# A change to a kernel

A Trainium2 kernel in raw Bass. Each change is traced through the code before it is run; then its result is given, and at the end why.

## The inputs

From the reference program:

~~~python
D_MODEL = 1024
BATCH = 1
SEQ = 1024
DEPTH = 1
D_LRU = 1024
LRU_HEADS = 16
LRU_BW = D_LRU // LRU_HEADS
RG_C = 8.0
CONV_K = 4
D_SSD = 1024
SSD_HEAD_DIM = 64
SSD_HEADS = D_SSD // SSD_HEAD_DIM
SSD_GROUPS = 4
SSD_STATE = 128
SSD_CHUNK = 128
SSD_CONV_DIM = D_SSD + 2 * SSD_GROUPS * SSD_STATE
D_MIX = D_LRU + D_SSD
IN_COLS = 2 * D_LRU + D_SSD + SSD_CONV_DIM + SSD_HEADS
MOE_GROUPS = 4
EXPERTS_PER_GROUP = 8
N_EXPERTS = MOE_GROUPS * EXPERTS_PER_GROUP
TOP_K = 2
D_EXPERT = 512
MOE_BLOCK = 128
EPS = 1e-6
kernel_name = "hybrid_rglru_ssd_hmoe_trunk"
~~~

The reference program's inputs, by name, type and shape:

~~~text
x: float32 [1, 1024, 1024]
norm_mix: float32 [1, 1024]
w_in: float32 [1, 1024, 5136]
lru_conv_w: float32 [1, 4, 1024]
lru_conv_b: float32 [1, 1024]
lru_wa: float32 [1, 16, 64, 64]
lru_ba: float32 [1, 16, 64]
lru_wx: float32 [1, 16, 64, 64]
lru_bx: float32 [1, 16, 64]
lru_lambda: float32 [1, 1024]
lru_norm: float32 [1, 1024]
ssd_conv_w: float32 [1, 4, 2048]
ssd_conv_b: float32 [1, 2048]
ssd_dt_bias: float32 [1, 16]
ssd_a_log: float32 [1, 16]
ssd_d: float32 [1, 16]
ssd_norm: float32 [1, 1024]
w_out: float32 [1, 2048, 1024]
norm_ffn: float32 [1, 1024]
w_coarse: float32 [1, 1024, 4]
b_coarse: float32 [1, 4]
w_fine: float32 [1, 4, 1024, 8]
b_fine: float32 [1, 4, 8]
w_gate: float32 [1, 32, 1024, 512]
w_up: float32 [1, 32, 1024, 512]
w_down: float32 [1, 32, 512, 1024]
final_norm: float32 [1024]
~~~

## The kernel

This version passes the check below. Parts that the changes do not touch are left out, as marked.

~~~python
from contextlib import ExitStack
import numpy as np
import concourse.bass as bass
from concourse import mybir
F32 = mybir.dt.float32
F32R = mybir.dt.float32r
I32 = mybir.dt.int32
ALU = mybir.AluOpType
ACT = mybir.ActivationFunctionType
AX_X = mybir.AxisListType.X
P = 128
D = 1024
SEQ = 1024
KT = D // P
TT = SEQ // P
NH = 16
HD = 64
NG = 4
CONV_K = 4
MG, EG = 4, 8
NE = MG * EG
DE = 512
EPS = 1e-6
DT_COL = 5 * D
GR = KT * P // 2
RAW, SPL = 4, 2
LRU_ORDER = [6, 0, 1, 2, 3, 4, 5, 7]
TILES = [("dt", 0)] + [("xbc", j) for j in range(2 * KT)]
Z_LAST = KT - 2
for _i in range(KT):
    TILES += [(_n, _i) for _n in ("zug" if _i < Z_LAST else "ugz")]
AT = {tile: 2 * n for n, tile in enumerate(TILES)}
N_GR = 2 * len(TILES)
W_ORDER = [q * KT + k for q in range(2) for k in LRU_ORDER]
W_ORDER += [n + q * KT for n in range(2 * KT, 3 * KT) for q in range(2)]
N_W = 4 * KT
NR = MG + NE
MAX_OVER = 15
NBLK = NE + MAX_OVER
NS_BLK = NE - 1
CH = KT + DE // P
KD = DE // P
# ... lines 43 to 49 stand in the diff
    PV[_n] = sum(PV_SIZES[m] for m in list(PV_SIZES)[:list(PV_SIZES).index(_n)])
NPV = sum(PV_SIZES.values())
class Steps:
    def __init__(self, eng, sem):
        self.eng, self.sem, self.done, self.turn = eng, sem, 0, None
    def link(self, ins):
        ins.then_inc(self.sem, 1)
        self.done += 1
        self.eng.wait_ge(self.sem, self.done if self.turn is None else self.turn + self.done)
    def begin(self, i, per):
        self.turn, self.first, self.per = i * per, self.done, per
    def end(self, trips):
        assert self.done - self.first == self.per, (self.done - self.first, self.per)
        self.turn, self.done = None, self.first + trips * self.per
def link(eng, ins, sem, value):
    ins.then_inc(sem, 1)
    eng.wait_ge(sem, value)
def wait(eng, sem, value):
    if not (isinstance(value, int) and value <= 0):
        eng.wait_ge(sem, value)
def overflow_blocks(eng, n_over, body):
    def some(lo, hi):
        with eng.Fori(lo, hi) as o:
            with eng.If(n_over > o):
                body(o)
    some(0, 3)
    with eng.If(n_over > 3):
        some(3, MAX_OVER)
def build(nc, a):
    with ExitStack() as ctx:
        def sb(name, shape, dt=F32):
            return ctx.enter_context(nc.sbuf_tensor(name, shape, dt))
        def sem(name):
            return ctx.enter_context(nc.semaphore(name))
        def dram(name, shape):
            return nc.dram_tensor(name, shape, F32).ap()
        acs_d, ea_d = dram("acs_d", [TT, NH, P]), dram("ea_d", [TT, NH, P])
        z_d, hr_d = dram("z_d", [KT, P, SEQ]), dram("hr_d", [KT, P, SEQ])
        h2_d, y_d = dram("h2_d", [SEQ, D]), dram("y_d", [2 * SEQ, D])
        x2_d, wts_d = dram("x2_d", [SEQ, D]), dram("wts_d", [2 * SEQ, 1])
        ps = ctx.enter_context(nc.psum_tensor("ps", [P, 8, 512], F32))
        def pair(b):
            return ps[:, b:b + 2, :].rearrange("p b n -> p (b n)")
# ... lines 93 to 99 stand in the diff
        tri = sb("tri", [P, P])
        tab_i = sb("tab_i", [P, 2, NBLK], I32)
        over = sb("over", [P, 18])
        over_i = sb("over_i", [P, 18], I32)
        wts = sb("wts", [P, 2, TT])
        pad = sb("pad", [P, 4])
        row_w, tab_o, idx_f = sb("row_w", [P, 2]), sb("tab_o", [P, 16], I32), sb("idx_f", [P, 4], I32)
        idx_t = sb("idx_t", [P, TT], I32)
        idx_g, idx_s = sb("idx_g", [P, 2], I32), sb("idx_s", [P, 1], I32)
        mixer = ExitStack()
        def hold(stack, name, shape, dt=F32):
            return stack.enter_context(nc.sbuf_tensor(name, shape, dt))
        XBX = hold(mixer, "XBX", [P, KT, SEQ])
        XBB = hold(mixer, "XBB", [P, KT, SEQ])
        XH = hold(mixer, "XH", [P, KT, SEQ], F32R)
        XL = hold(mixer, "XL", [P, KT, SEQ], F32R)
        T = hold(mixer, "T", [P, 8 * D])
# ... lines 117 to 123 stand in the diff
                n = int(np.prod(dims))
                assert at + n <= tile.shape[1], (at, dims)
                t = tile[:, at:at + n]
                if len(dims) == 2:
                    return t.rearrange("p (a b) -> p a b", b=dims[1])
                if len(dims) == 3:
                    return t.rearrange("p (a b c) -> p a b c", b=dims[1], c=dims[2])
                return t
            return area
        area = area_of(T)
        xall = T[:, :].rearrange("p (t n) -> p t n", n=D)
        STATE, XW, XDT = (area(1024 * k, D) for k in range(3))
        BT, SM = area(3072, NG, P), area(3584, NG, P)
        LQ = [area(4096 + 1024 * q, KT, P) for q in range(2)]
        EAB, ACCL = area(6144, KT, P), area(7168, D)
        HRT = [area(1024 * s, D) for s in (0, 1, 3, 2, 4, 5, 6, 7)]
# ... lines 140 to 146 stand in the diff
        JUNK = raw[:, 0:2, :].rearrange("p a n -> p (a n)")
        xn = [XBB[:, k, :] for k in range(3)]
        DG, junk = XBB[:, 3, :], XBB[:, 4, :]
        NS = TT * NH
        sv = {n: XBB[:, 5, 136 * k:136 * (k + 1)] for k, n in
              enumerate(["v", "nab", "e", "s", "s2", "p", "out"])}
        hrow = XBB[:, 5, 960:960 + 2 * NH].rearrange("p (a b) -> p a b", b=NH)
        EA, VR, ACS = (XBB[0:NH, q, :] for q in (4, 6, 7))
        second = ExitStack()
        hold(second, "over_x", [P, KT, SEQ])
        YLH = hold(second, "YLH", [P, KT, SEQ], F32R)
        YSH = hold(second, "YSH", [P, KT, SEQ], F32R)
        YSL = hold(second, "YSL", [P, KT, SEQ], F32R)
        YLT = hold(second, "YLT", [P, KT, SEQ], F32R)
        YLL = [YLT[:, s, :] for s in (0, 1, 3, 2, 4, 5, 6, 7)]
        second.close()
        third = ExitStack()
        hold(third, "over_x2", [P, KT, SEQ])
        LW = hold(third, "LW", [P, 2, KT, 512], F32R)
        third.close()
        iota, rowid1 = cst[:, 0:P], cst[:, P:P + 16]
        falling, above = cst[:, P + 16:P + 24], cst[:, P + 24:2 * P + 24]
        X2 = sb("X2", [P, TT, D])
        ring_dn = sb("ring_dn", [P, KD, D])
        split_b = sb("split_b", [P, 4, D], F32R)
        XB, YB, SGH = sb("XB", [P, D]), sb("YB", [P, D]), sb("SGH", [P, 2 * DE])
        SG, HID = SGH[:, 0:DE], SGH[:, DE:2 * DE]
        XTH, XTL = sb("XTH", [P, D], F32R), sb("XTL", [P, D], F32R)
        HTH, HTL = sb("HTH", [P, DE], F32R), sb("HTL", [P, DE], F32R)
        split_a = sb("split_a", [P, 2, D], F32R)
        late = sb("late", [P, 8, D])
# ... lines 178 to 184 stand in the diff
        WH, WL = parts[0::2], parts[1::2]
        wr = stay[:, 2048:2048 + KT * NR].rearrange("p (k n) -> p k n", n=NR)
        LG = stay[:, 2336:2336 + TT * NR].rearrange("p (t n) -> p t n", n=NR)
        nrow = stay[:, 2624:2624 + 2 * D + NR]
        def sems(*names):
            return [sem(n) for n in names]
        const_in, more_in, late_in = sems("const_in", "more_in", "late_in")
        x_in = [sem(f"x_in{t}") for t in range(TT)]
        act_step, dve_step, pool_step = sems("act_step", "dve_step", "pool_step")
        par_done, ones_ready, dg_ready, nm_mm = sems(
            "par_done", "ones_ready", "dg_ready", "nm_mm")
        dev_ready, xn_ready, xt_ready, xh_ready, xl_ready = sems(
            "dev_ready", "xn_ready", "xt_ready", "xh_ready", "xl_ready")
        vr_ready, vt_mm, acs_mm, row_mm, sp_arg, sp_exp, dt_ready, scr_out = sems(
            "vr_ready", "vt_mm", "acs_mm", "row_mm", "sp_arg", "sp_exp", "dt_ready", "scr_out")
        g_in = [sem(f"g_in{k}") for k in range(RAW)]
        g_lo, g_used = sems("g_lo", "g_used")
        tap_x, cv_x, silu_x = sems("tap_x", "cv_x", "silu_x")
        z_act, z_out, tap_u, u_ready, wblk_in, gt_mm, gate_act = sems(
            "z_act", "z_out", "tap_u", "u_ready", "wblk_in", "gt_mm", "gate_act")
# ... lines 205 to 209 left out
        xp_mm, ts_mm, st_mm, yo_mm, y_mm = sems("xp_mm", "ts_mm", "st_mm", "yo_mm", "y_mm")
        xw_ready, xdt_ready, bt_ready, sm_ready, diff_ready, e_ready, m_ready = sems(
            "xw_ready", "xdt_ready", "bt_ready", "sm_ready", "diff_ready", "e_ready",
            "m_ready")
        yo_used, st_upd, xd_ready, yt_done, comb = sems(
            "yo_used", "st_upd", "xd_ready", "yt_done", "comb")
# ... lines 216 to 224 left out
        def tiles_of(region):
            at = [0]
            def tile(*dims):
                n = int(np.prod(dims))
                t = region[:, at[0]:at[0] + n]
                at[0] += n
                assert at[0] <= region.shape[1]
                if len(dims) == 2:
                    return t.rearrange("p (a b) -> p a b", b=dims[1])
                if len(dims) == 3:
                    return t.rearrange("p (a b c) -> p a b c", b=dims[1], c=dims[2])
                return t
            return tile
        tile = tiles_of(stay[:, 1024:2048])
# ... lines 239 to 272 left out
        FSQ, ROW_X, ROW_Y = late[:, 6, :], XBS[0], XBS[1]
        ORDER = [0, 1, TT, 2, 3, 4, 5, 6, 7]
        BY_PE = (2, 4, 6)
        PE_BANK = {2: 2, 4: 0, 6: 2}
        ON_DVE = [t for t in ORDER if t not in BY_PE]
        x2_out, x2_from = z_out, 16 * (TT - 1)
# ... lines 279 to 285 left out
        def param(name, i):
            return pv[:, PV[name] + i:PV[name] + i + 1]
        def xb(j):
            return XBX[:, j, :] if j < KT else XBB[:, j - KT, :]
        def chunk_of(c):
            return slice(c * P, (c + 1) * P)
        s3 = lambda t, n=P: t.rearrange("p (a n) -> p a n", n=n)
        x_bank = lambda i: 2 if i >= Z_LAST else 2 * (i % 2)
        y_bank = lambda i: 0 if i >= Z_LAST else 2 - 2 * (i % 2)
        first_next = 2 * (2 * KT + 2)
        @block.sync
        def _(sp):
# ... lines 298 to 313 left out
            sp.dma_start(pv[:, :], a["pv"]).then_inc(const_in, 16)
# ... lines 315 to 324 left out
            def blocks(i):
                sp.dma_start(wblk, a["wblk"][i]).then_inc(wblk_in, 16)
# ... lines 327 to 332 left out
            for at in range(first_next):
                after(at)
                if at == 13:
                    sp.wait_ge(sp_exp, 5)
                    for rows, to in ((ACS, acs_d), (EA, ea_d)):
                        sp.dma_start(to.rearrange("c r l -> r c l"),
                                     rows.rearrange("r (c l) -> r c l", l=P)
# ... lines 340 to 344 left out
            def factors(c):
                if c >= 2:
                    sp.wait_ge(comb, c - 1)
                for q in range(2):
                    sp.dma_start(EAB[HD * q:HD * (q + 1)].rearrange("p j l -> p (j l)"),
                                 ea_d[c, KT * q:KT * (q + 1), :].rearrange("j l -> (j l)")
                                 .partition_broadcast(HD)).then_inc(ea_in, 16)
            for i in range(KT):
                if i >= 1:
# ... lines 354 to 356 left out
                    sp.wait_ge(gt_mm, 2 * i)
# ... lines 358 to 362 left out
                if i < Z_LAST:
                    sp.wait_ge(z_act, i + 1)
                    sp.dma_start(z_d[i], TI).then_inc(z_out, 16)
                after(at + 1)
                if i >= 1:
                    sp.wait_ge(lru_g, i)
                    sp.dma_start(hr_d[i - 1], HRR[(i - 1) % 2]).then_inc(hr_out, 16)
                for n in range(2, 6):
                    after(at + n)
                if i >= Z_LAST:
                    sp.wait_ge(z_act, i + 1)
                    sp.dma_start(z_d[i], TI).then_inc(z_out, 16)
# ... lines 375 to 388 left out
            sp.wait_ge(z_out, 16 * 7)
# ... lines 390 to 477 left out
        def _(pe):
            def granule_mms(at, bank, halves, ks=range(KT // 2)):
                q, w = at % 2, at % SPL
                pe.wait_ge(g_lo, at + 1)
                for k in ks:
                    col = slice(k * P, (k + 1) * P)
                    kk = q * (KT // 2) + k
                    for n, (wp, x) in enumerate(((GH, XH), (GH, XL), (GL, XH))):
                        for h in halves:
                            mm = pe.matmul(ps[:, bank + h, :], wp[:, w, col],
# ... lines 488 to 491 left out
            def project(tile, bank):
                for q in range(2):
                    granule_mms(AT[tile] + q, bank, (0, 1)).then_inc(g_used, 1)
            def keep_warm(count, bank):
                for _ in range(count):
                    pe.matmul(ps[:, bank, 0:P], ones[:, :], ones[:, :], start=True, stop=True)
# ... lines 498 to 521 left out
            for j in range(2 * KT):
# ... lines 523 to 525 left out
                if j == 0:
                    pe.wait_ge(vr_ready, 1)
                    for c in range(TT):
                        mm = pe.transpose(ps[:, 4, c * NH:(c + 1) * NH], VR[:, chunk_of(c)],
                                          ident[0:NH, 0:NH])
# ... lines 531 to 537 left out
                elif j == 3:
                    pe.wait_ge(sp_arg, 3)
                    for c in range(TT):
                        mm = pe.transpose(ps[0:NH, 6 + c // 4, (c % 4) * P:(c % 4 + 1) * P],
                                          colv[:, 0, c, :], ident[:, :])
                    mm.then_inc(row_mm, 1)
            def turn_chunk(c):
# ... lines 545 to 548 left out
                else:
                    pe.wait_ge(gate_act, 2 * c)
                    if c <= Z_LAST:
                        pe.wait_ge(yt_done, c)
                    else:
                        pe.wait_ge(z_act, c)
                for k in range(KT):
                    mm = pe.transpose(ps[:, 4 + k // 4, (k % 4) * P:(k % 4 + 1) * P],
                                      XBX[:, k, chunk_of(c)], ident[:, :])
                mm.then_inc(xp_mm, 1)
                if c < TT - 1:
                    for g in range(NG):
                        pe.transpose(ps[:, 6, g * P:(g + 1) * P], XBB[:, g, chunk_of(c)],
                                     ident[:, :])
                for g in range(NG):
                    mm = pe.matmul(ps[:, 7, g * P:(g + 1) * P], XBB[:, g, chunk_of(c)],
                                   XBB[:, NG + g, chunk_of(c)], start=True, stop=True)
                mm.then_inc(ts_mm, 1)
# ... lines 567 to 572 stand in the diff
                    for g in range(NG):
                        mm = pe.matmul(ps[:, 4 + g // 2, (g % 2) * 256:(g % 2 + 1) * 256],
# ... lines 575 to 599 stand in the diff
                    for q in range(2):
                        mm = pe.matmul(ps[HD * q:HD * (q + 1), bank + j // 4,
                                          (j % 4) * P:(j % 4 + 1) * P],
                                       XDT[:, (2 * j + q) * HD:(2 * j + q + 1) * HD],
                                       LQ[q][:, j, :], start=True, stop=True)
                mm.then_inc(y_mm, 1)
            for i in range(Z_LAST):
                if i == 0:
                    pe.wait_ge(cv_x, 15)
                else:
                    pe.wait_ge(gate_act, 2 * i)
                project(("z", i), x_bank(i))
                turn_chunk(i)
                if i == 0:
                    pe.wait_ge(cv_x, 16)
                else:
                    pe.wait_ge(g_act, i)
                project(("u", i), y_bank(i))
# ... lines 618 to 621 left out
                pe.wait_ge(st_upd, i + 1)
                diagonal(i, 4)
            for i in range(Z_LAST, KT):
                if i == 0:
                    pe.wait_ge(cv_x, 16)
                wait(pe, gate_act, 2 * i)
                project(("u", i), y_bank(i))
                turn_chunk(i)
                wait(pe, g_act, i)
                wait(pe, yt_done, i)
# ... lines 632 to 634 left out
                if i < KT - 1:
                    pe.wait_ge(st_upd, i + 1)
# ... lines 637 to 639 left out
            def product(y, w, t, bank, at, first, last):
                cols = slice(t * P, (t + 1) * P)
                for m, (yp, wp) in enumerate(((y[0], w[0]), (y[0], w[1]), (y[1], w[0]))):
                    mm = pe.matmul(ps[:, bank, :], yp[:, cols], wp,
# ... lines 644 to 646 left out
            def sums(acc, bank):
                for t in range(TT):
                    mm = pe.matmul(ps[:, bank, t:t + 1], acc[:, t * P:(t + 1) * P],
                                   ones[:, 0:1], start=True, stop=True)
                mm.then_inc(ss_mm, 1)
            for n in range(3 * KT):
# ... lines 653 to 662 left out
                if n == 0:
                    pe.wait_ge(gate_act, 16)
# ... lines 665 to 698 left out
            def turn_x2(t, half):
                if half == 0:
                    wait(pe, x2t0, t)
                else:
                    pe.wait_ge(x2_done, t + 1)
                    wait(pe, x2t1, t)
# ... lines 705 to 709 left out
            def logits(t, half):
                if half == 0:
                    pe.wait_ge(x2t0, t + 1)
                    wait(pe, lg_done, t - 1)
# ... lines 714 to 720 left out
            def ranks(t):
                pe.wait_ge(rk_in, t + 1)
                if t < TT - 1:
                    wait(pe, ab_in, t)
# ... lines 725 to 787 left out
            def split_product(bank, hi, lo, k, at, slot, last):
                pe.wait_ge(lo_made, at + 1)
                rows = slice(k * P, (k + 1) * P)
                for n, (x, w) in enumerate(((hi, WH), (hi, WL), (lo, WH))):
                    for h in range(2):
                        mm = pe.matmul(ps[:, bank + h, :], x[:, rows],
# ... lines 794 to 796 left out
            def gate_up(b, at, slot, ks=range(KT)):
                pe.wait_ge(xt_lo, b + 1)
                wait(pe, hid_ready, b)
                for n, k in enumerate(ks):
                    split_product(0, XTH, XTL, k, at + n, slot + n, k == KT - 1)
            def down(b, at, slot):
                pe.wait_ge(ht_lo, b + 1)
                wait(pe, yb_act, b)
# ... lines 805 to 842 left out
            def token_sum(t):
                n, bank = BY_PE.index(t), PE_BANK[t]
# ... lines 845 to 848 left out
                for h in range(2):
                    cols = slice(h * 512, (h + 1) * 512)
                    pe.matmul(ps[:, bank + h, :], ident[:, :], X2[:, t, cols], start=True,
                              stop=False)
                    for k in range(2):
                        mm = pe.matmul(ps[:, bank + h, :], DIAG[:, 2 * n + k, :],
# ... lines 855 to 859 left out
        def _(act):
# ... lines 861 to 863 left out
            def squares(t):
# ... lines 865 to 867 left out
                act.activation(stat[:, 1, t:t + 1], stat[:, 0, t:t + 1], ACT.Sqrt,
                               bias=eps[:, 0:1], scale=1.0 / D).then_inc(dev_ready, 1)
            def upper(t):
                act.wait_ge(xt_ready, t + 1)
                act.activation(XH[:, :, t * P:(t + 1) * P], s3(pair(2 * (t % 2))), ACT.Copy
# ... lines 873 to 879 left out
            link(act, act.activation(VR, pair(4)[0:NH, :], ACT.Copy), vr_ready, 1)
            act.wait_ge(more_in, 32)
            st.link(act.activation(hrow[:, 1, :], hrow[:, 1, :], ACT.Exp))
            def conv_tile(j):
                act.wait_ge(g_used, AT["xbc", j] + 2)
                link(act, act.activation(xb(j), pair(2 * (j % 2)), ACT.Identity,
                                         bias=param("ssd_cb", j),
                                         scale=param("ssd_cw", 48 + j)), tap_x, j + 1)
# ... lines 888 to 895 left out
            link(act, act.activation(colv[:, 2, :, :].rearrange("p c h -> p (c h)"),
                                     sv["p"][:, 0:NS], ACT.Exp), sp_exp, 2)
            act.activation(decb.rearrange("p c h -> p (c h)"), ps[:, 5, NS:2 * NS],
# ... lines 899 to 901 left out
            act.activation(EA, pair(6)[0:NH, :], ACT.Exp).then_inc(sp_exp, 1)
            link(act, act.activation(ACS, pair(6)[0:NH, :], ACT.Copy), sp_exp, 5)
            for j in range(4, KT):
                conv_tile(j)
            act.wait_ge(scr_out, 32)
            act.wait_ge(dt_ready, 1)
            for j in range(KT, 2 * KT):
                conv_tile(j)
            def z_tile(i, bank, scans):
                act.wait_ge(g_used, AT["z", i] + 2)
                wait(act, lru_done, scans)
                act.activation(TI, pair(bank), ACT.Silu).then_inc(z_act, 1)
            def square_lru(i):
                act.wait_ge(lru_g, i + 1)
                act.activation(AA, HRR[i % 2], ACT.Square).then_inc(sq_l, 1)
            def decay_exp(c):
                for q in range(2):
                    act.wait_ge(diff_ready, 2 * c + q + 1)
                    st.link(act.activation(LQ[q], LQ[q], ACT.Relu, scale=-1.0))
                    act.activation(LQ[q], LQ[q], ACT.Exp, scale=-1.0).then_inc(e_ready, 1)
# ... lines 922 to 934 stand in the diff
                st.link(act.activation(TR, TR, ACT.Tanh, bias=prep[:, 3, one],
                                       scale=prep[:, 3, one]))
                link(act, act.activation(A2, AA, ACT.Square), a2_act, i + 1)
                act.wait_ge(m2_ready, i + 1)
                act.activation(A2, A2, ACT.Sqrt, bias=eps[:, 1:2]).then_inc(sq_act, 1)
                act.wait_ge(g_used, AT["g", i] + 2)
                act.activation(TR, pair(x_bank(i)), ACT.Gelu_apprx_tanh).then_inc(g_act, 1)
            def weigh_lru(p):
                k = LRU_ORDER[p]
                if k < KT - 2:
                    act.wait_ge(hrt_in[p], 16)
                else:
                    act.wait_ge(lru_g, k + 1)
                if p == 0:
                    act.wait_ge(yo_mm, 7)
                act.activation(YLH[:, p, :], HRT[p] if k < KT - 2 else HRR[k % 2], ACT.Copy,
                               scale=param("lru_norm", k)).then_inc(ylh_act, 1)
            def turned_b(i):
                act.wait_ge(ts_mm, i + 1)
                wait(act, st_mm, i)
                act.activation(BT.rearrange("p g n -> p (g n)"), ps[:, 6, :], ACT.Copy
                               ).then_inc(bt_ready, 1)
            def lru_tap(i):
                act.wait_ge(g_used, AT["u", i] + 2)
                wait(act, hr_out, 16 * (i - 1))
                act.activation(HRR[i % 2], pair(y_bank(i)), ACT.Identity,
                               bias=param("lru_cb", i), scale=param("lru_cw", 24 + i)
                               ).then_inc(tap_u, 1)
            for i in range(Z_LAST):
# ... lines 964 to 970 left out
            if Z_LAST:
                square_lru(Z_LAST - 1)
            for i in range(Z_LAST, KT):
# ... lines 974 to 984 left out
            def deviation(part, bank, count):
                act.wait_ge(ss_mm, count)
                act.activation(stat[:, 3, part], ps[:, bank, 0:TT], ACT.Sqrt, bias=eps[:, 0:1],
                               scale=1.0 / D).then_inc(devo, 1)
            deviation(slice(0, TT), 7, 1)
            weigh_lru(3)
            for k in range(KT):
                act.wait_ge(yz, k + 1)
                act.activation(ZB[k % 3] if k < KT - 1 else TI, XBX[:, k, :], ACT.Square
# ... lines 994 to 996 left out
                act.activation(YSH[:, k, :], XBX[:, k, :], ACT.Copy,
                               scale=param("ssd_norm", k)).then_inc(ysh_act, 1)
                if k + 4 < KT:
                    weigh_lru(k + 4)
            deviation(slice(TT, 2 * TT), 0, 2)
            def turned_x2(t, half):
                act.wait_ge(tr1_mm if half else tr0_mm, t + 1)
                wait(act, lg_mm, t)
                act.activation(H2T[:, 4 * half:4 * half + 4, :], s3(ps[:, 4 + half, :]),
                               ACT.Copy).then_inc(x2t1 if half else x2t0, 1)
            for t in range(TT):
# ... lines 1008 to 1013 left out
                link(act, act.activation(stat[:, 1, t:t + 1], stat[:, 0, t:t + 1], ACT.Sqrt,
                                         bias=eps[:, 0:1], scale=1.0 / D), dev_ready,
# ... lines 1016 to 1028 left out
            def rows_hi(b):
                act.wait_ge(xb_mm, b + 1)
                act.activation(XTH[:, :], pair(2), ACT.Copy).then_inc(xt_hi, 1)
# ... lines 1032 to 1034 left out
            def rows_out(b, used):
                act.wait_ge(ch_used, used)
                wait(act, y_out, b * 16)
                act.activation(YB[:, :], pair(5), ACT.Copy).then_inc(yb_act, 1)
            act.wait_ge(last_mm, TT)
            for buf in range(2):
                act.activation(s3(XBS[buf]), ones[:, :].unsqueeze(1).to_broadcast([P, KT, P]),
                               ACT.Copy, scale=0.0).then_inc(xb_zero, 1)
# ... lines 1043 to 1086 left out
            for n, t in enumerate(BY_PE):
                for k in range(2):
                    act.activation(DIAG[:, 2 * n + k, :], ident[:, :], ACT.Copy,
                                   scale=wts[:, k, t:t + 1]).then_inc(diag_act, 1)
            for t in ORDER:
                if t in BY_PE:
                    act.wait_ge(sum_mm, sum_from + BY_PE.index(t) + 1)
                    rows = pair(PE_BANK[t])
                else:
                    act.wait_ge(x3_ready, ON_DVE.index(t) + 1)
                    rows = X2[:, t, :] if t < TT else ROW_X
                st.link(act.activation(FSQ, rows, ACT.Square, accum_out=stat[:, 4, t:t + 1]))
                act.activation(stat[:, 5, t:t + 1], stat[:, 4, t:t + 1], ACT.Sqrt,
                               bias=eps[:, 0:1], scale=1.0 / D).then_inc(dev3, 1)
        @block.vector
        def _(dve):
# ... lines 1103 to 1108 left out
            link(dve, dve.tensor_tensor(
                s3(DG), ident[:, :].unsqueeze(1).to_broadcast([P, KT, P]),
                pv[:, PV["norm_mix"]:PV["norm_mix"] + KT].unsqueeze(2).to_broadcast([P, KT, P]),
                ALU.mult), dg_ready, 1)
            def lower(t):
                dve.wait_ge(xh_ready, t + 1)
                cols = slice(t * P, (t + 1) * P)
                dve.tensor_tensor(XL[:, :, cols], s3(pair(2 * (t % 2))),
                                  XH[:, :, cols].bitcast(F32), ALU.subtract
                                  ).then_inc(xl_ready, 1)
            for t in range(TT + 2):
                if t < TT:
# ... lines 1121 to 1123 left out
                        dve.wait_ge(nm_mm, 1)
                    if t >= 3:
                        dve.wait_ge(xt_ready, t - 2)
                    dve.scalar_tensor_tensor(xn[t % 3], xall[:, t, :], stat[:, 2, t:t + 1],
                                             pair(6), ALU.mult, ALU.mult).then_inc(xn_ready, 1)
                if t >= 2:
                    lower(t - 2)
            def softplus_tail(v, e, s, s2, p, out):
                st.link(dve.tensor_scalar(s, e, 2.0, None, ALU.add))
                st.link(dve.reciprocal(s, s))
                st.link(dve.tensor_tensor(s, s, e, ALU.mult))
                st.link(dve.tensor_tensor(s2, s, s, ALU.mult))
                st.link(dve.tensor_scalar(p, s2, 1.0 / 15, None, ALU.mult))
                for n in (13, 11, 9, 7, 5, 3):
                    st.link(dve.scalar_tensor_tensor(p, p, 1.0 / n, s2, ALU.add, ALU.mult))
                st.link(dve.scalar_tensor_tensor(p, p, 1.0, s, ALU.add, ALU.mult))
                st.link(dve.tensor_scalar(p, p, 2.0, None, ALU.mult))
                st.link(dve.scalar_tensor_tensor(out, v, 0.0, p, ALU.max, ALU.add))
# ... lines 1142 to 1147 stand in the diff
            def conv_taps(acc, bank, w, done, count):
                for back in (1, 2, 3):
                    ins = dve.scalar_tensor_tensor(
                        acc[:, back:], pair(bank)[:, 0:SEQ - back], w(3 - back), acc[:, back:],
                        ALU.mult, ALU.add)
                    if back < 3:
                        st.link(ins)
                    else:
                        link(dve, ins, done, count)
            def conv_tile(j):
                dve.wait_ge(tap_x, j + 1)
                conv_taps(xb(j), 2 * (j % 2), lambda k: param("ssd_cw", 2 * KT * k + j), cv_x,
                          j + 1)
            conv_tile(0)
            dve.wait_ge(vt_mm, 1)
            dve.wait_ge(more_in, 32)
            st.link(dve.tensor_tensor(
                th(sv["v"][:, 0:NS]), th(ps[:, 4, 0:NS]),
                hrow[:, 0, :].unsqueeze(1).to_broadcast([P, TT, NH]), ALU.add))
# ... lines 1167 to 1171 left out
            link(dve, dve.scalar_tensor_tensor(
                th(sv["s"][:, 0:NS]), th(dt), -1.0,
                hrow[:, 1, :].unsqueeze(1).to_broadcast([P, TT, NH]), ALU.mult, ALU.mult),
                sp_arg, 2)
            st.link(dve.tensor_scalar(prep[:, 3, :], sv["out"][:, lam], 4.0, None, ALU.mult))
            st.link(dve.tensor_scalar(prep[:, 2, :], sv["out"][:, lam], -4.0, None, ALU.mult))
            st.link(dve.tensor_copy(colv[:, 1, :, :], th(dt)))
# ... lines 1179 to 1183 left out
            link(dve, dve.tensor_copy(by_half(colv[:, 0, :, :]), by_head(ps[:, 5, 0:NS])),
                 sp_arg, 3)
            link(dve, dve.tensor_tensor(by_head(sv["p"][:, 0:NS]), by_head(ps[:, 5, NS:2 * NS]),
                                        by_half(colv[:, 0, :, :]), ALU.subtract), sp_arg, 4)
            dve.wait_ge(sp_exp, 2)
            link(dve, dve.tensor_tensor(colv[:, 2, :, :], colv[:, 2, :, :], th(dt), ALU.mult),
# ... lines 1190 to 1192 left out
            y_of = lambda c: XBX[:, :, chunk_of(c)]
            def combine(c, bank):
# ... lines 1195 to 1197 left out
                if c == 0:
                    link(dve, dve.tensor_tensor(y, s3(pair(bank)), y, ALU.add), yt_done, 1)
                    return
                link(dve, dve.tensor_tensor(EAB, s3(pair(bank)), EAB, ALU.add), yt_done, c + 1)
                link(dve, dve.tensor_tensor(y, EAB, y, ALU.add), comb, c)
            def lru_scan(i):
                hr = HRR[i % 2]
                dve.wait_ge(a2_act, i + 1)
                link(dve, dve.scalar_tensor_tensor(A2, A2, 1.0, TR, ALU.add, ALU.mult),
                     m2_ready, i + 1)
                st.link(dve.scalar_tensor_tensor(TI, TI, 1.0, hr, ALU.add, ALU.mult))
                dve.wait_ge(sq_act, i + 1)
                st.link(dve.scalar_tensor_tensor(TI, TI, 0.5, A2, ALU.mult, ALU.mult))
                link(dve, dve.tensor_tensor_scan(hr, AA, TI, 0.0, ALU.mult, ALU.add),
                     lru_done, i + 1)
                dve.wait_ge(g_act, i + 1)
                link(dve, dve.tensor_tensor(hr, hr, TR, ALU.mult), lru_g, i + 1)
            def per_head(table):
                return table.unsqueeze(2).to_broadcast([P, NH, HD])
            def chunk(c):
                dve.wait_ge(xp_mm, c + 1)
                wait(dve, y_mm, c)
                xt = s3(pair(4), HD)
                dve.tensor_tensor(s3(XDT, HD), xt, per_head(colv[:, 1, c, :]), ALU.mult
                                  ).then_inc(xdt_ready, 1)
                if c < TT - 1:
                    wait(dve, st_mm, c)
                    dve.tensor_tensor(s3(XW, HD), xt, per_head(colv[:, 2, c, :]), ALU.mult
                                      ).then_inc(xw_ready, 1)
                dve.wait_ge(ts_mm, c + 1)
                link(dve, dve.tensor_tensor(SM, s3(ps[:, 7, :]), tri[:, :].unsqueeze(1)
                                            .to_broadcast([P, NG, P]), ALU.mult),
                     sm_ready, c + 1)
                for q in range(2):
                    dve.wait_ge(e_ready, 2 * c + q + 1)
                    half = LQ[q].rearrange("p (g k) l -> p g k l", g=NG)
                    dve.tensor_tensor(half, half, SM.unsqueeze(2).to_broadcast([P, NG, 2, P]),
                                      ALU.mult).then_inc(m_ready, 1)
            def state(c):
                if c >= 1:
                    dve.wait_ge(yo_mm, c)
                    dve.wait_ge(ea_in, 32 * c)
                    link(dve, dve.tensor_tensor(EAB, s3(pair(6)), EAB, ALU.mult), yo_used, c)
# ... lines 1241 to 1243 left out
                if c == 0:
                    link(dve, dve.tensor_copy(STATE, pair(4)), st_upd, 1)
                    return
                st.link(dve.tensor_tensor(s3(STATE, HD), s3(STATE, HD),
                                          per_head(decb[:, c, :]), ALU.mult))
                link(dve, dve.tensor_tensor(STATE, STATE, pair(4), ALU.add), st_upd, c + 1)
            def weigh_lru(p):
                k = LRU_ORDER[p]
                dve.wait_ge(ylh_act, p + 1)
                if p == 0:
                    dve.wait_ge(yo_mm, 7)
                if p == KT - 1:
                    dve.wait_ge(ss_mm, 1)
                dve.scalar_tensor_tensor(YLL[p], HRT[p] if k < KT - 2 else HRR[k % 2],
                                         param("lru_norm", k), YLH[:, p, :].bitcast(F32),
                                         ALU.mult, ALU.subtract).then_inc(yll_done, 1)
            dve.wait_ge(more_in, 32)
            def lru_taps(i):
                dve.wait_ge(tap_u, i + 1)
                conv_taps(HRR[i % 2], y_bank(i), lambda k: param("lru_cw", KT * k + i), u_ready,
                          i + 1)
            for i in range(Z_LAST):
# ... lines 1266 to 1271 left out
            if Z_LAST:
                combine(Z_LAST - 1, 4)
                lru_scan(Z_LAST - 1)
            for i in range(Z_LAST, KT):
# ... lines 1276 to 1283 left out
            def times_z(k):
# ... lines 1285 to 1289 left out
                link(dve, dve.tensor_tensor(y, y, ZB[k % 3] if k < KT - 1 else TI, ALU.mult),
# ... lines 1291 to 1327 left out
            def second_choice(t):
# ... lines 1329 to 1332 left out
                wait(dve, rk_mm, t)
# ... lines 1334 to 1341 left out
            def addends(t):
                wait(dve, tab_used, t - 1)
# ... lines 1344 to 1359 left out
            for m in range(3 * TT):
                t, cols = m % TT, slice(0, 512) if m // TT != 1 else slice(512, D)
# ... lines 1362 to 1375 left out
            link(dve, dve.tensor_tensor(wr, wr, s3(pair(2))[:, :, 0:1].to_broadcast([P, KT, NR]),
# ... lines 1377 to 1492 left out
            def rows_lo(b):
                dve.wait_ge(xt_hi, b + 1)
                dve.tensor_tensor(XTL[:, :], pair(2), XTH[:, :].bitcast(F32),
# ... lines 1496 to 1553 left out
            def row_sum():
# ... lines 1555 to 1558 left out
                dve.scalar_tensor_tensor(ROW_X, pair(5), row_w[:, 0:1], ROW_X, ALU.mult, ALU.add
                                         ).then_inc(x3_ready, 1)
            def normalized(n):
# ... lines 1562 to 1565 left out
                dve.scalar_tensor_tensor(out, pair(PE_BANK[t]) if t in BY_PE else out,
# ... lines 1567 to 1579 left out
        def _(pool):
            st = Steps(pool, pool_step)
            one = ones[:, 0:1]
            def split(at):
                n = W_ORDER[at - N_GR] if at >= N_GR else None
                r = at % RAW
                hi, lo = (g[:, at % SPL, :] for g in (GH, GL))
                pool.wait_ge(g_in[r], 16 * (at // RAW + 1))
                if n is None:
                    wait(pool, g_used, at + 1 - SPL)
                elif n >= 3 * KT:
                    pool.wait_ge(pass_mm, 2 * TT)
                    hi, lo = (LW[:, q, n - 3 * KT, :] for q in range(2))
                else:
                    n = n if n >= 2 * KT else at - N_GR
                    hi, lo = (g[:, n % SPL, :] for g in (GH, GL))
# ... lines 1596 to 1602 left out
                st.link(pool.tensor_tensor(hi, raw[:, r, :], one.to_broadcast([P, GR]),
                                           ALU.mult))
                pool.tensor_tensor(lo, raw[:, r, :], hi.bitcast(F32), ALU.subtract
                                   ).then_inc(g_lo, 1)
            def decays(c, q):
                pool.wait_ge(l_in[q], 16 * (c + 1))
                pool.tensor_tensor(LQ[q], LQ[q], colv[:, 0, c, KT * q:KT * (q + 1)].unsqueeze(2)
                                   .to_broadcast([P, KT, P]), ALU.subtract
                                   ).then_inc(diff_ready, 1)
            def skip_term(c):
                pool.wait_ge(xp_mm, c + 1)
                y = XBX[:, :, chunk_of(c)]
                pool.tensor_tensor(y, y, pv[:, PV["ssd_d"]:PV["ssd_d"] + KT].unsqueeze(2)
                                   .to_broadcast([P, KT, P]), ALU.mult).then_inc(xd_ready, 1)
            def add_squares(acc, part, first, ready, done, count):
                pool.wait_ge(ready, count)
                if first:
                    ins = pool.tensor_tensor(acc, part, one.to_broadcast([P, D]), ALU.mult)
# ... lines 1621 to 1639 left out
            for m in range(2, N_W):
                split(N_GR + m)
                k = m - 2
                if k < KT:
                    if k == 0:
                        pool.wait_ge(yll_done, 1)
                    add_squares(ACCS, ZB[k % 3] if k < KT - 1 else TI, k == 0, sqs, accs, k + 1)
# ... lines 1647 to 1650 left out
            def gather(b, buf, turned):
                wait(pool, xb_mm, turned)
                st.link(pool.tensor_copy(idx_g[:, buf:buf + 1], tab_i[:, 1, bass.ds(b, 1)]))
                pool.tensor_tensor(pad[:, 0:1], one, one, ALU.mult)
                pool.indirect_dma_start(
                    out=XBS[buf], out_offset=None, in_=h2_d,
                    in_offset=bass.IndirectOffsetOnAxis(ap=idx_g[:, buf:buf + 1], axis=0),
                    bounds_check=SEQ - 1, oob_is_err=False).then_inc(xb_in[buf], 16)
            def scatter(b):
                pool.wait_ge(yb_act, b + 1)
                wait(pool, y_out, b * 16)
                st.link(pool.tensor_copy(idx_s[:, :], tab_i[:, 0, bass.ds(b, 1)]))
                pool.tensor_tensor(pad[:, 1:2], one, one, ALU.mult)
                pool.indirect_dma_start(
                    out=y_d, out_offset=bass.IndirectOffsetOnAxis(ap=idx_s[:, 0:1], axis=0),
# ... lines 1666 to 1693 left out
            def last_rows(col, out, source, count):
                pool.indirect_dma_start(
                    out=out, out_offset=None, in_=source,
                    in_offset=bass.IndirectOffsetOnAxis(ap=idx_f[:, col:col + 1], axis=0),
# ... lines 1698 to 1704 left out
            pool.tensor_tensor(pad[:, 2:3], one, one, ALU.mult)
            pool.indirect_dma_start(
                out=y_d, out_offset=bass.IndirectOffsetOnAxis(ap=idx_f[:, 1:2], axis=0),
# ... lines 1708 to 1717 left out
            pool.tensor_tensor(pad[:, 3:4], one, one, ALU.mult)
            last_rows(2, ROW_Y, y_d, 2 * SEQ)
            st.turn = None
            for n, t in enumerate(ORDER):
                pool.wait_ge(o_ready, n + 1)
                rows, index = ((X2[:, t, :], idx_t[:, t:t + 1]) if t < TT
                               else (ROW_X, idx_f[:, 0:1]))
                pool.indirect_dma_start(
                    out=a["out"].rearrange("t p d -> (t p) d"),
                    out_offset=bass.IndirectOffsetOnAxis(ap=index, axis=0),
                    in_=rows, in_offset=None, bounds_check=SEQ - 1,
                    oob_is_err=False).then_inc(out_done, 16)
            pool.wait_ge(out_done, 16 * (TT + 1))
            pool.wait_ge(scr_out, 32)
def kernel(**inputs):
    import concourse.bacc as bacc
    from concourse.bass_utils import run_bass_kernel_spmd
    f = {k: np.asarray(v) for k, v in inputs.items()}
    rows = lambda v: v.reshape(-1, P).T
    w_in = f["w_in"][0]
    w_dt = np.concatenate([w_in[:, DT_COL:], np.zeros((D, P - NH), np.float32)], axis=1)
    tiles = np.concatenate([w_in[:, :DT_COL], w_dt], axis=1).reshape(2, KT // 2, P, -1, P)
    tiles = tiles.transpose(3, 0, 2, 1, 4).reshape(-1, 2, P, GR)
    lru, gate, z, xbc, dt = 0, 8, 16, 24, 40
    order = [dt, z]
# ... lines 1743 to 1756 stand in the diff
    hpar = np.stack([f["ssd_dt_bias"][0], f["ssd_a_log"][0]])
    wout = f["w_out"][0].reshape(2, KT, P, 2, 512).transpose(0, 3, 1, 2, 4).reshape(-1, P, 512)
    wout = wout[W_ORDER]
    fine = f["w_fine"][0].transpose(1, 0, 2).reshape(D, NE)
    wr = np.concatenate([f["w_coarse"][0], fine], axis=1).reshape(KT, P, NR).transpose(1, 0, 2)
    nrow = np.concatenate([f["norm_ffn"][0], f["final_norm"], f["b_coarse"][0],
                           f["b_fine"][0].reshape(-1)])
    gu = np.stack([f["w_gate"][0].reshape(NE, KT, P, DE), f["w_up"][0].reshape(NE, KT, P, DE)],
                  axis=3).reshape(NE, KT, P, 2 * DE)
    moe = np.concatenate([gu, f["w_down"][0].reshape(NE, DE // P, P, D)], axis=1)
    n = np.arange(P, dtype=np.float32)
    tok = np.arange(TT)[None, :] * P + np.arange(P)[:, None]
    cst = np.concatenate([
        np.broadcast_to(n, (P, P)), tok + 1, SEQ + tok + 1,
        np.broadcast_to(EG - np.arange(EG), (P, EG)), n[:, None] < n[None, :]],
        axis=1).astype(np.float32)
    tri = (n[None, :] >= n[:, None]).astype(np.float32)
    arrays = {
        "x": f["x"].reshape(TT, P, D), "win": win, "wblk": wblk, "pv": pv,
        "hpar": hpar, "wout": wout, "wr": wr, "nrow": nrow, "moe": moe.reshape(NE * CH, P, D),
        "cst": cst, "tri": tri, "ident": np.eye(P, dtype=np.float32)}
    nc = bacc.Bacc("TRN2", target_bir_lowering=False, num_devices=1)
    a, feeds = {}, {}
    for name, v in arrays.items():
        feeds["in_" + name] = np.ascontiguousarray(v)
# ... lines 1782 to 1785 left out
    return r.results[0]["out_x"].reshape(1, SEQ, D)
~~~

## The check

Each version is built for the chip and then run in the instruction-level simulator with its race detector on. The run must end, and the outputs must be finite and agree with the reference within bounds. A version can fail by a data race, a semaphore race, a deadlock, NaN or inf, wrong values, a read of memory that it has not written, or a refusal by the build. The simulator fills memory that was never written with NaN and refuses most reads of bytes that still belong to an earlier tile.

## Change 1, to the kernel above

~~~diff
--- before.py
+++ after.py
@@ -43,7 +43,7 @@
 HL = 6
 GU_AT, DN_AT = KT - CH, KT
 FINAL_AT = NS_BLK * CH + GU_AT
-PV_SIZES = dict(norm_mix=8, lru_cw=32, lru_cb=8, lru_ba=8, lru_bx=8, lam=8, lru_norm=8,
+PV_SIZES = dict(norm_mix=8, lru_cw=32, lru_cb=8, lru_ba=8, lru_bx=16, lam=8, lru_norm=8,
                 ssd_norm=8, ssd_cw=64, ssd_cb=16, ssd_d=8)
 PV = {}
 for _n, _s in PV_SIZES.items():
@@ -93,7 +93,7 @@
         pv = sb("pv", [P, NPV])
         ident = sb("ident", [P, P])
         ones = sb("ones", [P, P])
-        prep = sb("prep", [P, 4, 8])
+        prep = sb("prep", [P, 5, 8])
         eps = sb("eps", [P, 2])
         stat = sb("stat", [P, 8, 16])
         cst = sb("cst", [P, 128 + 16 + 8 + 128])
@@ -117,7 +117,7 @@
         raw = hold(mixer, "raw", [P, RAW, GR])
         GH = hold(mixer, "GH", [P, SPL, GR], F32R)
         GL = hold(mixer, "GL", [P, SPL, GR], F32R)
-        M = hold(mixer, "M", [P, 6912])
+        M = hold(mixer, "M", [P, 6784])
         mixer.close()
         def area_of(tile):
             def area(at, *dims):
@@ -140,7 +140,7 @@
         area = area_of(M)
         TR, AA, TI, A2 = (area(1024 * k, D) for k in range(4))
         HRR = [area(4096 + 1024 * k, D) for k in range(2)]
-        colv, decb, wblk = area(6144, 3, TT, NH), area(6528, TT, NH), area(6656, 2, P)
+        colv, decb, wblk = area(6144, 3, TT, NH), area(6528, TT, NH), area(6656, P)
         ZB = [A2, TR, AA]
         ACCS = HRR[0]
         H2, H2T = [area(0, D), area(1024, D)], area(2048, KT, P)
@@ -178,7 +178,7 @@
         XBS = [XB[:, :], late[:, 7, :]]
         ring_gu = sb("ring_gu", [P, KT, D])
         split_c = sb("split_c", [P, 6, D], F32R)
-        stay = sb("stay", [P, 4864])
+        stay = sb("stay", [P, 4840])
         ring = [ring_gu[:, j, :] if j < KT else ring_dn[:, j - KT, :] for j in range(CH)]
         parts = [t[:, n, :] for t, m in ((split_a, 2), (split_b, 4), (split_c, 6))
                  for n in range(m)]
@@ -567,6 +567,15 @@
             def states(c):
                 pe.wait_ge(xdt_ready, c + 1)
                 pe.wait_ge(sm_ready, c + 1)
+                if c >= 1:
+                    if c < TT - 1:
+                        pe.wait_ge(bt_ready, c + 1)
+                    pe.wait_ge(st_upd, c)
+                    for j in range(KT):
+                        mm = pe.matmul(ps[:, 6 + j // 4, (j % 4) * P:(j % 4 + 1) * P],
+                                       STATE[:, j * P:(j + 1) * P],
+                                       XBB[:, NG + j // 2, chunk_of(c)], start=True, stop=True)
+                    mm.then_inc(yo_mm, 1)
                 if c < TT - 1:
                     pe.wait_ge(xw_ready, c + 1)
                     pe.wait_ge(bt_ready, c + 1)
@@ -575,25 +584,16 @@
                                        BT[:, g, :], XW[:, g * 256:(g + 1) * 256],
                                        start=True, stop=True)
                     mm.then_inc(st_mm, 1)
-                if c >= 1:
-                    pe.wait_ge(st_upd, c)
-                    for j in range(KT):
-                        mm = pe.matmul(ps[:, 6 + j // 4, (j % 4) * P:(j % 4 + 1) * P],
-                                       STATE[:, j * P:(j + 1) * P],
-                                       XBB[:, NG + j // 2, chunk_of(c)], start=True, stop=True)
-                    mm.then_inc(yo_mm, 1)
             def gates(i):
                 pe.wait_ge(u_ready, i + 1)
                 pe.wait_ge(wblk_in, 16 * (i + 1))
-                for g in (0, 1) if i < Z_LAST else (1, 0):
-                    bank = y_bank(i) if g else 6
-                    if g == 0 and i >= 1:
-                        pe.wait_ge(yo_used, i)
-                    for h in range(2):
-                        mm = pe.matmul(ps[:, bank + h, :], wblk[:, g, :],
-                                       HRR[i % 2][:, h * 512:(h + 1) * 512],
+                wait(pe, yo_used, i)
+                for h in range(2):
+                    for q, bank in enumerate((6, y_bank(i))):
+                        mm = pe.matmul(ps[:, bank + h, :], wblk[HD * q:HD * (q + 1), :],
+                                       HRR[i % 2][HD * q:HD * (q + 1), h * 512:(h + 1) * 512],
                                        start=True, stop=True)
-                    mm.then_inc(gt_mm, 1)
+                mm.then_inc(gt_mm, 1)
             def diagonal(c, bank):
                 pe.wait_ge(m_ready, 2 * c + 2)
                 for j in range(KT):
@@ -922,13 +922,17 @@
             def lru_gates(i):
                 one = slice(i, i + 1)
                 wait(act, lru_g, i)
-                for n, g in enumerate((0, 1) if i < Z_LAST else (1, 0)):
-                    act.wait_ge(gt_mm, 2 * i + n + 1)
-                    if g == 1:
-                        act.wait_ge(z_out, 16 * (i + 1 if i < Z_LAST else i))
-                    link(act, act.activation(TI if g else TR, pair(y_bank(i) if g else 6),
-                                             ACT.Tanh, bias=prep[:, g, one], scale=0.5),
-                         gate_act, 2 * i + n + 1)
+                lo, hi = slice(0, HD), slice(HD, P)
+                act.wait_ge(gt_mm, i + 1)
+                act.activation(TR[lo, :], pair(6)[lo, :], ACT.Tanh, bias=prep[lo, 0, one],
+                               scale=0.5)
+                link(act, act.activation(TR[hi, :], pair(y_bank(i))[hi, :], ACT.Tanh,
+                                         bias=prep[hi, 0, one], scale=0.5), gate_act, 2 * i + 1)
+                act.wait_ge(z_out, 16 * (i + 1 if i < Z_LAST else i))
+                act.activation(TI[lo, :], pair(6)[hi, :], ACT.Tanh, bias=prep[hi, 1, one],
+                               scale=0.5)
+                link(act, act.activation(TI[hi, :], pair(y_bank(i))[lo, :], ACT.Tanh,
+                                         bias=prep[lo, 4, one], scale=0.5), gate_act, 2 * i + 2)
                 wait(act, accl, i)
                 st.link(act.activation(AA, TR, ACT.Exp, bias=prep[:, 2, one],
                                        scale=prep[:, 2, one]))
@@ -1142,6 +1146,8 @@
             cols = lambda name: pv[:, PV[name]:PV[name] + 8]
             st.link(dve.tensor_scalar(prep[:, 0, :], cols("lru_ba"), 0.5, None, ALU.mult))
             st.link(dve.tensor_scalar(prep[:, 1, :], cols("lru_bx"), 0.5, None, ALU.mult))
+            st.link(dve.tensor_scalar(prep[:, 4, :], pv[:, PV["lru_bx"] + 8:PV["lru_bx"] + 16],
+                                      0.5, None, ALU.mult))
             lam = slice(NS, NS + KT)
             th = lambda t: t.rearrange("p (c h) -> p c h", h=NH)
             st.link(dve.tensor_scalar(sv["v"][:, lam], cols("lam"), -1.0, None, ALU.mult))
@@ -1743,14 +1749,14 @@
     for i in range(8):
         order += [lru + i, xbc + 2 * i, xbc + 2 * i + 1, gate + i, z + i + 1]
     win = tiles[order[:-1]].reshape(N_GR, P, GR)
-    wblk = np.zeros((KT, P, 2, P), np.float32)
-    for g, name in enumerate(("lru_wa", "lru_wx")):
-        for q in range(2):
-            s = slice(HD * q, HD * (q + 1))
-            wblk[:, s, g, s] = f[name][0].reshape(KT, 2, HD, HD)[:, q]
+    pairs = [f[name][0].reshape(KT, 2, HD, HD) for name in ("lru_wa", "lru_wx")]
+    wblk = np.concatenate([np.concatenate([pairs[0][:, 0], pairs[1][:, 0]], axis=2),
+                           np.concatenate([pairs[1][:, 1], pairs[0][:, 1]], axis=2)], axis=1)
+    bx = f["lru_bx"][0].reshape(KT, 2, 1, HD)
+    bx = [np.tile(bx[:, q], (1, 2, 1)).reshape(KT, P).T for q in range(2)]
     pv = np.concatenate([
         rows(f["norm_mix"][0]), rows(f["lru_conv_w"][0]), rows(f["lru_conv_b"][0]),
-        rows(f["lru_ba"][0].reshape(-1)), rows(f["lru_bx"][0].reshape(-1)),
+        rows(f["lru_ba"][0].reshape(-1)), bx[0], bx[1],
         rows(f["lru_lambda"][0]), rows(f["lru_norm"][0]), rows(f["ssd_norm"][0]),
         rows(f["ssd_conv_w"][0]), rows(f["ssd_conv_b"][0]),
         rows(np.repeat(f["ssd_d"][0], HD))], axis=1)
~~~

### Trace

Step 1. The hunks in order.
- `PV_SIZES`: `lru_bx` goes from 8 to 16, so `NPV` goes from 176 to 184 and `lam` and later names shift by 8.
- `prep` goes from `[P, 4, 8]` to `[P, 5, 8]`.
- `M` goes from 6912 to 6784 columns, and `wblk` becomes `area(6656, P)`.
- `stay` goes from 4864 to 4840 columns.
- `states`: the `yo_mm` matmuls (banks 6 and 7) move ahead of the `st_mm` matmuls and gain a wait on `bt_ready`.
- `gates`: four K=64 matmuls go into bank pairs 6 and `y_bank(i)`, with one `gt_mm` increment per call instead of two.
- `lru_gates`: four half-partition Tanh activations, one `gt_mm` wait at `i + 1`, and still two `gate_act` increments.
- DVE: a new write of `prep[:, 4, :]`.
- Host: `wblk` becomes `[KT, P, P]`, and `bx` becomes two column sets in `pv`.

Step 2. Does the `pv` layout agree between host and device? The sizes are 8+32+8+8+16+8+8+8+64+16+8 = 184. The host puts `bx[0], bx[1]` (8 columns each) directly after `lru_ba`, before `lru_lambda`. `np.tile(bx[:, q], (1, 2, 1))` on (8, 1, 64) gives (8, 2, 64), reshaped to (8, 128) and transposed to (128, 8). Column i of `bx[q]` therefore holds head q's bias of tile i in both partition halves. `prep[:, 1]` reads columns 0 to 7 and `prep[:, 4]` reads columns 8 to 15. The layouts match.

Step 3. Do the buffers still fit? `wblk` ends at 6656 + 128 = 6784, exactly the new `M`. In `stay`, `nrow` ends at 2624 + 2048 + 36 = 4708, below 4840; any other use above that is not printed. The two growths are 32 bytes each against shrinkages of 512 and 96 bytes per partition, so space falls.

Step 4. Is the new block arithmetic right? `wblk` rows 0 to 63 are [wa0 | wx0], and rows 64 to 127 are [wx1 | wa1]. With q=0, bank pair 6 receives wa0 in partitions 0 to 63 and wx0 in 64 to 127. With q=1, `y_bank(i)` receives wx1 in the low half and wa1 in the high half. ACT takes `TR[lo]` from pair 6 low and `TR[hi]` from `y_bank` high: both are a-gates. `TI[lo]` comes from pair 6 high with `prep[hi, 1]` (bias of head 0). `TI[hi]` comes from `y_bank` low with `prep[lo, 4]` (bias of head 1). Each value meets its own weights and bias. Input and bias start on the same partition in every call, and the start partitions 0 and 64 are both quadrant starts.

Step 5. Do the two row tiles collide in PSUM? The Trainium skill's PSUM page warns that TensorE writes from different row tiles into one bank and quadrant collide. Here q=0 writes banks 6 and 7 while q=1 writes `y_bank` and `y_bank + 1`, with `y_bank` in {0, 2}. The banks are disjoint, which disposes of the question.

Step 6. Is the moved `yo_mm` block ordered? It overwrites banks 6 and 7. Bank 6 holds the BT transposes, read by ACT in `turned_b`, which increments `bt_ready`; the new `pe.wait_ge(bt_ready, c + 1)` covers c = 1 to 6. At c = 7 no transposes are made (`if c < TT - 1`). Bank 7 is read by DVE into `SM`, covered by `sm_ready, c + 1`. `STATE` is covered by `st_upd, c`. On DVE, `state(c)` waits `yo_mm, c`, then works on `EAB`, and later updates `STATE`; nothing there feeds back into the moved block. No cycle appears here.

Step 7. Do the `gate_act` waiters still fit? ACT links values 2i+1 and 2i+2 per call, so `wait(pe, gate_act, 2 * i)` and `pe.wait_ge(gate_act, 16)` remain reachable. The second ACT Tanh of each pair carries the increment, and that engine's queue is FIFO, with the link's increment on the last of each pair. The first TR half is also read by the later `AA` Exp, behind the second link.

Step 8. Who else waits on `gt_mm`? Previously `mm.then_inc(gt_mm, 1)` stood inside the g loop, giving 2 per call and 16 in all. Now it stands after both loops, giving 1 per call and 8 in all. ACT was changed to `act.wait_ge(gt_mm, i + 1)`. The sync queue has, under `if i >= 1:` in its `for i in range(KT)` loop, `sp.wait_ge(gt_mm, 2 * i)`. No hunk touches that line. Lines 354-356 and 358-362 around it are left out.

Step 9. Run that wait by hand.
- At i=1, SP wants `gt_mm` ≥ 2. After `gates(0)` it is 1, so SP needs `gates(1)` to finish first.
- `gates(1)` waits `wblk_in` ≥ 32, i.e. the second `blocks` load. `wblk` is a single buffer, read by `gates(0)`, and the wait's old meaning was that those reads are over. The natural place for `blocks(1)` is therefore behind this wait on the same SP queue, though that call itself is not printed.
- In the middle, i=4 wants 8, the total of all eight calls, `gates(7)` included.
- At i=5 it wants 10, at i=7 it wants 14, and `gt_mm` never exceeds 8.

Step 10. Could the hidden placement rescue it? Suppose `blocks(1)` were issued earlier. At i=4, `gates(7)` would have to finish, which needs `u_ready` 8. That needs tile ("u", 7), whose granules lie far beyond `first_next` = 36 and come through `after(at + n)` calls later in the same SP loop. With any placement, i=5 asks for a count that is never produced. The only escape would be a hidden guard keeping the wait from the later i, which the printed `2 * i` under `i >= 1` makes implausible.

Step 11. What follows from SP stalling at i=1? SP stops issuing granules, the z_0 store `sp.dma_start(z_d[i], TI)` having already gone out at i=0. PE stalls in `gates(1)` or earlier, ACT in `lru_gates(1)` and DVE behind it. No engine other than PE increments `gt_mm` in the printed code.

Step 12. Weighing. The layout, the gate arithmetic, the banks and the moved matmuls all hold up. The sync queue's stale count of 2 per tile on a semaphore now raised once per tile holds on every schedule. It is met at the second trip of the SP loop, before any wrong value could reach an output. The forecast is a hang.

Verdict before the run: it deadlocks (chance of passing: 3 in 100).

### Result

The version deadlocked.

~~~text
DeadlockException: Deadlock detected!
simulate(): machine quiescent with 7 timeline(s) still parked — deadlock:
  Core 0: SP waits for PE, PE waits for SP.
  The program has branches, so an instruction said to be still to come may never run.
  Core 0: SP is stuck at I-169 (DMACopy, kernel.py:326): gt_mm (Sem145) is 1 and must be >= 2. PE I-2501 (Matmult, kernel.py:593) would add 1, but comes 4 instructions after I-2497, where PE is stuck; 6 more instructions would add to it.
  Core 0: PE is stuck at I-2497 (EventSemaphore, just before kernel.py:593): wblk_in (Sem144) is 16 and must be >= 32. SP I-169 (DMACopy, kernel.py:326) would add 16, but SP is stuck at it; 6 more instructions would add to it.
  Core 0: PL is stuck at I-9132 (EventSemaphore, just before kernel.py:1609): g_in2 (Sem133) is 176 and must be >= 192. SP I-171 (DMACopy, kernel.py:308) would add 16, but comes 1 instruction after I-169, where SP is stuck; 16 more instructions would add to it.
  Core 0: DVE is stuck at I-7457 (EventSemaphore, just before kernel.py:1207): y_mm (Sem163) is 1 and must be >= 2. PE I-2519 (Matmult, kernel.py:601) would add 1, but comes 21 instructions after I-2497, where PE is stuck; 6 more instructions would add to it.
  Core 0: ACT is stuck at I-6233 (Activation, kernel.py:927): gt_mm (Sem145) is 1 and must be >= 2. PE I-2501 (Matmult, kernel.py:593) would add 1, but comes 4 instructions after I-2497, where PE is stuck; 6 more instructions would add to it.
~~~

## Why change 1 failed

Another version passed the same check. Against the failing version:

~~~diff
--- before.py
+++ after.py
@@ -593,7 +593,8 @@
                         mm = pe.matmul(ps[:, bank + h, :], wblk[HD * q:HD * (q + 1), :],
                                        HRR[i % 2][HD * q:HD * (q + 1), h * 512:(h + 1) * 512],
                                        start=True, stop=True)
-                mm.then_inc(gt_mm, 1)
+                        if h == 1:
+                            mm.then_inc(gt_mm, 1)
             def diagonal(c, bank):
                 pe.wait_ge(m_ready, 2 * c + 2)
                 for j in range(KT):
@@ -923,9 +924,10 @@
                 one = slice(i, i + 1)
                 wait(act, lru_g, i)
                 lo, hi = slice(0, HD), slice(HD, P)
-                act.wait_ge(gt_mm, i + 1)
+                act.wait_ge(gt_mm, 2 * i + 1)
                 act.activation(TR[lo, :], pair(6)[lo, :], ACT.Tanh, bias=prep[lo, 0, one],
                                scale=0.5)
+                act.wait_ge(gt_mm, 2 * i + 2)
                 link(act, act.activation(TR[hi, :], pair(y_bank(i))[hi, :], ACT.Tanh,
                                          bias=prep[hi, 0, one], scale=0.5), gate_act, 2 * i + 1)
                 act.wait_ge(z_out, 16 * (i + 1 if i < Z_LAST else i))
~~~

The change moves `mm.then_inc(gt_mm, 1)` out of the gate loop, so `gates(i)` raises `gt_mm` once per tile, where the passing kernel raised it twice. ACT's wait was rewritten to `i + 1`. SP's wait was not: `sp.wait_ge(gt_mm, 2 * i)` still guards the single `wblk` buffer against being reloaded while `gates(i - 1)` reads it.

After `gates(0)` the count is 1. SP, at the `wblk` copy for i=1 (I-169), must see 2. The next increment is I-2501, in `gates(1)`. PE reaches it only past `wblk_in` ≥ 32 and is parked with 16, and the missing 16 come from I-169 itself. SP and PE thus wait on each other; the Pool, DVE and ACT waits in the message follow from them.

In the passing kernel the old count of 2 per tile made `2 * i` mean "all gates of tile i-1 are done".

Hunk 1 of the repair restores two increments per call, one per bank pair. Hunk 2 moves ACT to `2 * i + 1` and `2 * i + 2`. This is a cure: all three counts agree again.

The rule, a wait may not ask for more than is supplied by the increments that do not themselves depend on that wait, comes from the code and the message. A chip would hang as well: the Trainium skill's page on hangs names unsatisfiable semaphore waits as a cause. Not run on one.

The trace in hindsight. Step 8 decided it by counting `gt_mm` increments and finding the untouched `2 * i`; step 9's first trip gives exactly the reported cycle. Recounted: 2 × 8 = 16 increments before, 8 after; SP wants 2 at i=1, 8 at i=4, 10 at i=5. Steps 9 and 10 rested on left-out lines for where `blocks(1)` is issued; the message settles it, since I-169 is the `wblk` copy and waits for `gt_mm` ≥ 2. The order in step 6 and the gate layout in steps 2 and 4 stay in the passing version, and its check found no fault in them.

To carry over. When an edit changes how many times a loop body increments a semaphore, list every wait on that semaphore on every engine, including queues the diff does not touch, and recompute each threshold for the first and last trip.
